# A change to a kernel

A Trainium2 kernel in Tile for eight cores. Each change is traced through the code before it is run; then its result is given, and at the end why.

## The inputs

From the reference program:

~~~python
D_MODEL = 1024
BATCH = 1
SEQ = 512
DEPTH = 1
DEC_BATCH = 1
DEC_SEQ = 1024
PAST_LEN = 128
N_MEM = 256
MIX_WIDTH = D_MODEL
RET_WIDTH = MIX_WIDTH // 2
RET_HEADS = 4
RET_HEAD_DIM = RET_WIDTH // RET_HEADS
RET_CHUNK = 128
SGU_WIDTH = MIX_WIDTH - RET_WIDTH
SGU_GROUPS = 4
SGU_GROUP_DIM = SGU_WIDTH // SGU_GROUPS
SGU_CHUNK = 128
XA_HEADS = 4
XA_HEAD_DIM = D_MODEL // XA_HEADS
D_FF = ((-(-8 * D_MODEL // 3)) + 255) // 256 * 256
W_IN_COLS = 4 * RET_WIDTH + 2 * SGU_WIDTH
ROPE_BASE = 10000.0
EPS = 1e-6
N_NORMS = 7
NORM_PRE_MIX, NORM_POST_MIX, NORM_PRE_XA, NORM_POST_XA, NORM_MEM, NORM_PRE_FFN, NORM_POST_FFN = range(N_NORMS)
kernel_name = "hybrid_retention_sgu_encoder"
_drawn_inputs = setup_float32
def setup_float32(seed: int = 0) -> dict:
    key = jax.random.key(0)
    ks = jax.random.split(key, 20)
    nrm = jax.random.normal
    f32 = jnp.float32
    base_lg = jnp.log(1.0 - 2.0 ** (-5.0 - jnp.arange(RET_HEADS, dtype=f32)))
    return {
        "x_prompt": nrm(ks[0], (BATCH, SEQ, D_MODEL), f32),
        "x_sample": nrm(ks[1], (DEC_BATCH, DEC_SEQ, D_MODEL), f32),
        "mem_prompt": nrm(ks[2], (BATCH, N_MEM, D_MODEL), f32),
        "mem_sample": nrm(ks[3], (DEC_BATCH, N_MEM, D_MODEL), f32),
        "norm_w": 1.0 + 0.05 * nrm(ks[4], (DEPTH, N_NORMS, D_MODEL), f32),
        "w_in": nrm(ks[5], (DEPTH, D_MODEL, W_IN_COLS), f32) * D_MODEL ** -0.5,
        "ret_log_gamma": base_lg[None, None, :] * jnp.exp(0.1 * nrm(ks[6], (DEPTH, 2, RET_HEADS), f32)),
        "ret_gn_w": 1.0 + 0.05 * nrm(ks[7], (DEPTH, RET_WIDTH), f32),
        "sgu_norm_w": 1.0 + 0.05 * nrm(ks[8], (DEPTH, SGU_WIDTH), f32),
        "sgu_w": nrm(ks[9], (DEPTH, SGU_GROUPS, SGU_CHUNK, SGU_CHUNK), f32) * SGU_CHUNK ** -0.5,
        "sgu_b": 1.0 + 0.1 * nrm(ks[10], (DEPTH, SGU_GROUPS, SGU_CHUNK), f32),
        "w_out": nrm(ks[11], (DEPTH, MIX_WIDTH, D_MODEL), f32) * MIX_WIDTH ** -0.5,
        "xa_wq": nrm(ks[12], (DEPTH, D_MODEL, D_MODEL), f32) * D_MODEL ** -0.5,
        "xa_wkv": nrm(ks[13], (DEPTH, D_MODEL, 2 * D_MODEL), f32) * D_MODEL ** -0.5,
        "xa_wo": nrm(ks[14], (DEPTH, D_MODEL, D_MODEL), f32) * D_MODEL ** -0.5,
        "ffn_w_gu": nrm(ks[15], (DEPTH, D_MODEL, 2 * D_FF), f32) * D_MODEL ** -0.5,
        "ffn_w_down": nrm(ks[16], (DEPTH, D_FF, D_MODEL), f32) * D_FF ** -0.5,
    }
def setup_float32(seed=0):
    import zlib
    import numpy as np
    out = dict(_drawn_inputs(seed))
    spreads = {}
    factors = {}
    for name, (base, spread) in spreads.items():
        noise = np.random.default_rng([zlib.crc32(name.encode()), seed]).standard_normal(out[name].shape)
        drawn = base * np.exp(spread * noise) if base else spread * noise
        out[name] = __import__('jax').numpy.asarray(drawn.astype(out[name].dtype))
    for name, factor in factors.items():
        out[name] = (out[name] * factor).astype(out[name].dtype)
    return out
def setup_inputs():
    return {k: jnp.asarray(v).astype(jnp.bfloat16) for k, v in setup_float32(0).items()}
~~~

## The kernel

This version passes the check below.

~~~python
import math
import numpy as np
import ml_dtypes
from concourse import bass, mybir
from concourse.kernels.custom_comms.operand import get_peer_info
from concourse.libnrt import ArmIdentity
F32 = mybir.dt.float32
BF16 = mybir.dt.bfloat16
ACT = mybir.ActivationFunctionType
OP = mybir.AluOpType
EPS = 1e-6
D = 1024
NFF = 22
GROUPS8 = [list(range(8))]
def input_shard_spec():
    return {
        "x_prompt": (None, ("core_a", "core_b"), None),
        "x_sample": (None, ("core_a", "core_b", "hbm"), None),
    }
def _tables():
    bf = ml_dtypes.bfloat16
    half = 64
    inv = (10000.0 ** (-np.arange(half, dtype=np.float32) / half)).astype(np.float32)
    cs = np.zeros((8, 128, 2, 192), np.float32)
    ex = np.zeros((8, 7, 192), np.int16)
    sel = np.zeros((8, 2, 7, 4), np.int16)
    for c in range(8):
        pos = np.concatenate([c * 128 + np.arange(128), c * 64 + np.arange(64)]).astype(np.float32)
        ang = inv[:, None] * pos[None, :]
        cs[c, :64, 0] = np.cos(ang)
        cs[c, 64:, 0] = np.cos(ang)
        cs[c, :64, 1] = -np.sin(ang)
        cs[c, 64:, 1] = np.sin(ang)
        for k in range(7):
            src = (c + k + 1) % 8
            for lo, n in ((0, 128), (128, 64)):
                i = np.arange(n)
                if src < c:
                    ex[c, k, lo:lo + n] = (i + 1) + n * (c - 1 - src)
                    sel[c, 0, k] = 1
                else:
                    ex[c, k, lo:lo + n] = (n - i) + n * (src - c - 1)
                    sel[c, 1, k] = 1
    j = np.arange(128)[:, None]
    i = np.arange(128)[None, :]
    dist = np.zeros((128, 2 * 128 + 3), np.float32)
    dist[:, 0:128] = np.maximum(i - j, 0)
    dist[:, 128:256] = np.maximum(j - i, 0)
    dist[:, 256] = 127 - np.arange(128)
    dist[:, 257] = np.maximum(63 - np.arange(128), 0)
    dist[:, 258] = np.arange(128)
    mats = np.zeros((128, 4, 128), np.float32)
    mats[:, 0] = np.eye(128)
    mats[:, 1] = np.roll(np.eye(128), 64, axis=0)
    mats[:, 2] = np.eye(128) - 1.0 / 128
    mats[:, 3] = 1.0 / 128
    return (cs.reshape(1024, 384).astype(bf), np.concatenate([ex.reshape(8, 1344), sel.reshape(8, 56)], 1), dist,
            mats.reshape(128, 512).astype(bf))
def kernel(tc, ins, outs):
    nc = tc.nc
    NOSYNC = mybir.DependencyInfo(mybir.DependencyClass.NoSync, mybir.DependencyReason.DATA)
    cs_d, ex_d, dist_d, mats_d = [
        nc.inline_tensor(a, name=n) for a, n in zip(_tables(), ("t_cs", "t_ex", "t_dist", "t_mats"))
    ]
    pid = nc.sync.partition_id()
    par = pid % 2
    pidp = nc.gpsimd.partition_id()
    parp = pidp % 2
    from contextlib import ExitStack
    st = ExitStack()
    with st:
        cpool = st.enter_context(tc.tile_pool(name="const", bufs=1))
        wpool = st.enter_context(tc.tile_pool(name="w", bufs=9))
        pmm = st.enter_context(tc.psum_pool(name="pmm", bufs=4))
        pms = st.enter_context(tc.psum_pool(name="pms", bufs=4))
        wk2 = st.enter_context(tc.tile_pool(name="wk2", bufs=2))
        mst = ExitStack()
        mixp = mst.enter_context(tc.tile_pool(name="mix", bufs=1))
        work = mixp
        def ct(shape, dt, name):
            return cpool.tile(shape, dt, name=name)
        def cm(shape, dt, name):
            return mixp.tile(shape, dt, name=name)
        def ps_mm():
            return pmm.tile([128, 512], F32, name="ps_mm")
        def ps_ms():
            return pms.tile([128, 512], F32, name="ps_ms")
        def ps_tb():
            return pms.tile([128, 1024], BF16, name="ps_ms")
        x_s = cm([128, D], BF16, "x_s")
        x_p = cm([128, D], BF16, "x_p")
        nc.sync.dma_start(out=x_s[:], in_=ins["x_sample"][0])
        nwr = ct([56, 128], BF16, "nwr")
        nc.scalar.dma_start(out=nwr[:], in_=ins["norm_w"][0].rearrange("n (t p) -> (n t) p", p=128))
        mats = ct([128, 4, 128], BF16, "mats")
        nc.scalar.dma_start(out=mats[:], in_=mats_d[:, :].rearrange("p (a b) -> p a b", a=4))
        ident, perm, cmat, ones128 = (mats[:, k, :] for k in range(4))
        nc.sync.dma_start(out=x_p[0:64], in_=ins["x_prompt"][0, bass.ds(par * 64, 64), :])
        nc.sync.dma_start(out=x_p[64:128], in_=ins["x_prompt"][0, bass.ds((1 - par) * 64, 64), :])
        cs = cm([128, 2, 192], BF16, "cs")
        nc.sync.dma_start(out=cs[:], in_=cs_d[bass.ds(pid * 128, 128), :].rearrange("p (a b) -> p a b", a=2))
        lgb = ct([128, 8], BF16, "lgb")
        nc.scalar.dma_start(out=lgb[:], in_=ins["ret_log_gamma"].rearrange("a d h -> (a d h)").partition_broadcast(128))
        dist = cm([128, 259], F32, "dist")
        nc.scalar.dma_start(out=dist[:], in_=dist_d[:, :])
        def wload(src, c0):
            t = wpool.tile([128, 8, 512], BF16, name="wt")
            for q in range(0, 8, 2):
                nc.sync.dma_start(out=t[:, q:q + 2, :], in_=src.rearrange("(t p) c -> p t c", p=128)[:, q:q + 2, c0:c0 + 512])
            return t
        win = ins["w_in"][0]
        w_k, w_v = wload(win, 512), wload(win, 1024)
        memT = cm([128, 8, 512], BF16, "memT")
        w_q = wload(win, 0)
        mem = wpool.tile([128, 4, D], BF16, name="wt")
        for a in range(4):
            nc.sync.dma_start(out=mem[:, a, :], in_=ins["mem_prompt" if a < 2 else "mem_sample"][0, (a % 2) * 128:(a % 2 + 1) * 128, :])
        wkv = cm([128, 2, 8, 128], BF16, "wkv")
        wkv_v = ins["xa_wkv"][0].rearrange("(t p) (two c) -> p two t c", p=128, two=2)
        for a in range(2):
            nc.sync.dma_start(out=wkv[:, a, :, :], in_=wkv_v[:, a, :, bass.ds(pid * 128, 128)])
        gnr = ct([4, 128], BF16, "gnr")
        nc.gpsimd.dma_start(out=gnr[:], in_=ins["ret_gn_w"][0].rearrange("(h p) -> h p", p=128))
        sgw = cm([128, 4, 128], BF16, "sgw")
        nc.gpsimd.dma_start(out=sgw[:], in_=ins["sgu_w"][0].rearrange("g p q -> p g q"))
        sgb = cm([128, 4, 128], BF16, "sgb")
        nc.gpsimd.dma_start(out=sgb[:], in_=ins["sgu_b"][0].rearrange("g p -> (g p)").partition_broadcast(128).rearrange("p (g i) -> p g i", g=4))
        snw = cm([128, 512], BF16, "snw")
        nc.gpsimd.dma_start(out=snw[:], in_=ins["sgu_norm_w"][0].partition_broadcast(128))
        ex = cm([128, 1400], mybir.dt.int16, "ex")
        nc.gpsimd.dma_start(out=ex[:], in_=ex_d[bass.ds(pidp, 1), :].rearrange("a b -> (a b)").partition_broadcast(128))
        sgwp = cm([64, 4, 128], BF16, "sgwp")
        sgv = ins["sgu_w"][0].rearrange("g p q -> p g q")
        nc.gpsimd.dma_start(out=sgwp[:, :, 0:64], in_=sgv[bass.ds(parp * 64, 64), :, bass.ds(parp * 64, 64)])
        nc.gpsimd.dma_start(out=sgwp[:, :, 64:128], in_=sgv[bass.ds(parp * 64, 64), :, bass.ds((1 - parp) * 64, 64)])
        sgbp = cm([128, 4, 64], BF16, "sgbp")
        for t in range(4):
            nc.gpsimd.dma_start(out=sgbp[:, t, :], in_=ins["sgu_b"][0, t, bass.ds(parp * 64, 64)].partition_broadcast(128))
        w_vs, w_u, w_g = [wload(win, c) for c in (2560, 2048, 1536)]
        w_o = [wload(ins["w_out"][0], c) for c in (0, 512)]
        w_xq = [wload(ins["xa_wq"][0], c) for c in (0, 512)]
        w_xo = [wload(ins["xa_wo"][0], c) for c in (0, 512)]
        ones1 = ct([128, 128], BF16, "ones1")
        nc.vector.memset(ones1[:], 1.0)
        epsb = ct([128, 3], F32, "epsb")
        for k, v in enumerate((D * EPS, 128 * EPS, -math.log(16.0))):
            nc.vector.memset(epsb[:, k:k + 1], v)
        wu = ps_ms()
        for _ in range(48):
            nc.tensor.matmul(wu[:, 0:128], ones1[:], ones1[:], start=True, stop=True)
        pt = ps_tb()
        nc.tensor.transpose(pt[:, 0:56], nwr[:], ident[0:56, 0:56])
        nw = ct([128, 7, 8], BF16, "nw")
        nc.vector.tensor_scalar(nw[:].rearrange("p a b -> p (a b)"), pt[:, 0:56], 32.0, None, OP.mult)
        lns = math.log(128.0 ** -0.5)
        I32 = mybir.dt.int32
        def rsqrt(src, eps, shape, out=None):
            p, c = shape
            v = wk2.tile([128, 4], F32, name="rq_v")[0:p, 0:c]
            nc.vector.tensor_scalar(v, src, eps, None, OP.add)
            y = wk2.tile([128, 4], F32, name="rq_y")[0:p, 0:c]
            nc.vector.tensor_scalar(y.bitcast(I32), v.bitcast(I32), -0.5, float(0x5F3759DF), OP.mult, OP.add)
            t = wk2.tile([128, 4], F32, name="rq_t")[0:p, 0:c]
            for it in range(2):
                nc.vector.scalar_tensor_tensor(t, v, -0.5, y, OP.mult, OP.mult)
                nc.vector.tensor_tensor(t, t, y, OP.mult)
                o = out if (it == 1 and out is not None) else y
                nc.vector.scalar_tensor_tensor(o, t, 1.5, y, OP.add, OP.mult)
            return o
        def act_rstd(src, out, tmp, k):
            i0 = nc.scalar.activation(tmp, src, ACT.Ln, bias=epsb[0:src.shape[0], k:k + 1])
            lnexp.append(i0)
            lnexp.append(nc.scalar.activation(out, tmp, ACT.Exp, scale=-0.5))
        lnexp = []
        exps = []
        p0 = nc.scalar.preload_act_table_set("natural_log_exp_and_others")
        def tok_rstd(ss, k):
            rl = wk2.tile([128, 4], F32, name="tn_rl")
            rs = wk2.tile([128, 4], F32, name="tn_rs")
            exps.append(nc.scalar.activation(rl[:, 0:k], ss, ACT.Ln, bias=epsb[:, 0:1]))
            exps.append(nc.scalar.activation(rs[:, 0:k], rl[:, 0:k], ACT.Exp, scale=-0.5))
            tc.add_manual_dep(exps[-2].ins, p0.ins.name, NOSYNC)
            return rs
        def tok_norm(x_ap):
            sq = work.tile([128, D], BF16, name="tn_sq")
            ss = wk2.tile([128, 1], F32, name="tn_ss")
            nc.scalar.activation(sq[:], x_ap, ACT.Square, accum_out=ss[:])
            rs = tok_rstd(ss[:], 1)
            xn = wk2.tile([128, D], BF16, name="tn_xn")
            nc.vector.tensor_scalar(xn[:], x_ap, rs[:, 0:1], None, OP.mult)
            return xn
        def transpose8(xn, out_ap, wcol):
            pt = ps_tb()
            for t in range(8):
                nc.tensor.transpose(pt[:, t * 128:(t + 1) * 128], xn[:, t * 128:(t + 1) * 128], ident)
            src = pt[:].rearrange("p (a b) -> p a b", a=8)
            if wcol is None:
                nc.scalar.copy(out_ap, src)
            else:
                hev.append(nc.vector.tensor_tensor(out_ap, src, nw[:, wcol, :].unsqueeze(2).to_broadcast([128, 8, 128]), OP.mult))
        NS = {0: 128, 1: 64}
        hev = []
        hT = {g: cm([128, 8, 128], BF16, f"hT{g}") for g in (0, 1)}
        def after(ins_, *firsts):
            for f in firsts:
                tc.add_manual_dep(ins_.ins, f.ins.name, NOSYNC)
            return ins_
        transpose8(tok_norm(x_s[:]), hT[0][:], 0)
        transpose8(tok_norm(x_p[:]), hT[1][:], 0)
        hx = list(hev)
        def proj_bank(wt_of, rhs_of, n, ntile, nk=8):
            ps = ps_mm()
            for t in range(ntile):
                for k in range(nk):
                    nc.tensor.matmul(ps[:, t * n:(t + 1) * n], wt_of(t, k), rhs_of(k), start=k == 0, stop=k == nk - 1)
            return ps
        def rope(ps, g, name, out=None):
            n = NS[g]
            lo = 0 if g == 0 else 128
            a = work.tile([128, 4, n], BF16, name=f"rp_a{g}")
            nc.scalar.copy(a[:].rearrange("p h i -> p (h i)"), ps[:, 0:4 * n])
            p2 = ps_ms()
            nc.tensor.matmul(p2[:, 0:4 * n], perm, a[:].rearrange("p h i -> p (h i)"), start=True, stop=True)
            cosb = cs[:, 0, lo:lo + n].unsqueeze(1).to_broadcast([128, 4, n])
            sinb = cs[:, 1, lo:lo + n].unsqueeze(1).to_broadcast([128, 4, n])
            t1 = work.tile([128, 4, n], BF16, name=f"rp_t{g}")
            nc.vector.tensor_tensor(t1[:], a[:], cosb, OP.mult)
            t2 = work.tile([128, 4, n], BF16, name=f"rp_u{g}")
            nc.vector.tensor_tensor(t2[:], p2[:, 0:4 * n].rearrange("p (h i) -> p h i", h=4), sinb, OP.mult)
            o = cm([128, 4, n], BF16, f"{name}{g}")[:] if out is None else out
            nc.vector.tensor_tensor(o, t1[:], t2[:], OP.add)
            return o
        lg = ct([128, 8], F32, "lg")
        nc.vector.tensor_copy(lg[:], lgb[:])
        dec = ct([128, 3, 4], F32, "dec")
        for r, dr in ((0, 0), (1, 0), (2, 1)):
            after(nc.vector.tensor_scalar(dec[:, r, :], lg[:, 4 * dr:4 * dr + 4], dist[:, 256 + r:257 + r], lns, OP.mult, OP.add), hx[1])
        exps.append(nc.scalar.activation(dec[:], dec[:], ACT.Exp))
        S_mine = cm([128, 2, 1024], BF16, "S_mine")
        S_all = cm([128, 7, 1024], BF16, "S_all")
        kr, vv, qr = {}, {}, {}
        for g in (0, 1):
            n = NS[g]
            kr[g] = rope(proj_bank(lambda t, k: w_k[:, k, t * 128:(t + 1) * 128], lambda k: hT[g][:, k, 0:n], n, 4), g, "kr")
            ps = ps_mm()
            for k in range(8):
                nc.tensor.matmul(ps[0:n, :], hT[g][:, k, 0:n], w_v[:, k, :], start=k == 0, stop=k == 7)
            vv[g] = cm([n, 512], BF16, f"vv{g}")
            nc.scalar.copy(vv[g][:], ps[0:n, :])
            pt = ps_tb()
            for h in range(4):
                nc.tensor.transpose(pt[0:n, h * 128:(h + 1) * 128], kr[g][:, h, :], ident)
            for dr in (0, 1):
                row = (2 if dr else g)
                kd = work.tile([n, 4, 128], BF16, name=f"kd{g}{dr}")
                kvd = nc.vector.tensor_tensor(kd[:], pt[0:n, 0:512].rearrange("p (h d) -> p h d", h=4),
                                              dec[0:n, row, :].unsqueeze(2).to_broadcast([n, 4, 128]), OP.mult)
                ps = ps_ms()
                for h in range(4):
                    nc.tensor.matmul(ps[:, h * 128:(h + 1) * 128], kd[:, h, :], vv[g][:, h * 128:(h + 1) * 128],
                                     start=True, stop=True)
                nc.scalar.copy(S_mine[:, dr, g * 512:(g + 1) * 512], ps[:])
        mixT = {g: ct([128, 8, NS[g]], BF16, f"mixT{g}") for g in (0, 1)}
        sdT, qd = {}, {}
        qrm = cm([128, 4, 192], BF16, "qrm")
        for g in (0, 1):
            lo = 128 * g
            qr[g] = rope(proj_bank(lambda t, k: w_q[:, k, t * 128:(t + 1) * 128], lambda k: hT[g][:, k, 0:NS[g]], NS[g], 4), g, "qr",
                         out=qrm[:, :, lo:lo + NS[g]])
        kv_all = ct([128, 8, 1024], BF16, "kv_all")
        with tc.collective(replica_groups=GROUPS8, shared_outs=[S_all[:], kv_all[:]], sems=2) as cc:
            recv, recv_kv = cc.sems
            phys = {}
            for k in range(128):
                a = ArmIdentity(k, n=128)
                phys[a.logical] = a.pa
            for arm in tc.SwitchCoreId([mybir.EngineType.Pool]):
                me = arm.logical % 8
                base = arm.logical - me
                for k in range(1, 8):
                    r = (me + k) % 8
                    peer = get_peer_info(arm.pa, phys[base + r])
                    dr = 0 if r > me else 1
                    slot = (me - r) % 8 - 1
                    cc.remote_dma(S_all[:, slot, :], S_mine[:, dr, :], remote_sem=recv,
                                  pid=peer.peer_pid, routing_id=peer.peer_routing_id,
                                  dma_engine_mask=peer.peer_dma_mask)
            wkw = cm([128, 2, 8, 128], BF16, "wkw")
            for a in range(2):
                nc.vector.tensor_tensor(wkw[:, a], wkv[:, a], nw[:, 4, :].unsqueeze(2).to_broadcast([128, 8, 128]), OP.mult)
            ssm = wk2.tile([128, 4], F32, name="ssm")
            for a in range(4):
                sq = work.tile([128, D], BF16, name="tn_sq")
                nc.scalar.activation(sq[:], mem[:, a, :], ACT.Square, accum_out=ssm[:, a:a + 1])
            rsm = tok_rstd(ssm[:], 4)
            for a in range(4):
                xn = wk2.tile([128, D], BF16, name="tn_xn")
                nc.vector.tensor_scalar(xn[:], mem[:, a, :], rsm[:, a:a + 1], None, OP.mult)
                pt = ps_tb()
                for t in range(8):
                    nc.tensor.transpose(pt[:, t * 128:(t + 1) * 128], xn[:, t * 128:(t + 1) * 128], ident)
                src = pt[:].rearrange("p (a b) -> p a b", a=8)
                nc.scalar.copy(memT[:, 0:4, a * 128:(a + 1) * 128], src[:, 0:4])
                nc.vector.tensor_copy(memT[:, 4:8, a * 128:(a + 1) * 128], src[:, 4:8])
            kv_mine = cm([128, 1024], BF16, "kv_mine")
            pk = ps_mm()
            for t in range(8):
                nc.tensor.matmul(pk[:], wkw[:, 0, t, :], memT[:, t, :], start=t == 0, stop=t == 7)
            nc.scalar.copy(kv_mine[:, 0:512], pk[:])
            pv = ps_mm()
            for a in range(4):
                for t in range(8):
                    nc.tensor.matmul(pv[:, a * 128:(a + 1) * 128], memT[:, t, a * 128:(a + 1) * 128], wkw[:, 1, t, :],
                                     start=t == 0, stop=t == 7)
            nc.scalar.copy(kv_mine[:, 512:1024], pv[:])
            inc = cc.remote_dma_broadcast_einops(kv_all[:], kv_mine[:], remote_sem=recv_kv, repeat="R p f -> S p R f")
            cc.wait_inc(recv, 3 * 16 + 4 * 8, acquire=[S_all[:]], expected_ns=9000)
            cc.wait_inc(recv_kv, inc, acquire=[kv_all[:]])
        dt_arg = work.tile([128, 4, 128], F32, name="dt_arg")
        DT = cm([128, 4, 128], BF16, "DT")
        for h in range(4):
            after(nc.vector.tensor_scalar(dt_arg[:, h, :], dist[:, 0:128], lg[:, h:h + 1], lns, OP.mult, OP.add), kvd)
            nc.vector.scalar_tensor_tensor(dt_arg[:, h, :], dist[:, 128:256], lg[:, 4 + h:5 + h], dt_arg[:, h, :], OP.mult, OP.add)
        exps.append(nc.scalar.activation(DT[:], dt_arg[:], ACT.Exp))
        pt = ps_tb()
        nc.tensor.transpose(pt[:, 0:4], gnr[:], ident[0:4, 0:4])
        gnw = ct([128, 4], F32, "gnw")
        nc.vector.tensor_scalar(gnw[:], pt[:, 0:4], 0.5 * 128.0 ** 0.5, None, OP.mult)
        lsel = ct([128, 2, 7, 4], F32, "lsel")
        for d_ in range(2):
            after(nc.vector.tensor_tensor(lsel[:, d_], ex[:, 1344 + 28 * d_:1372 + 28 * d_].rearrange("p (k h) -> p k h", k=7),
                                          lg[:, 4 * d_:4 * d_ + 4].unsqueeze(1).to_broadcast([128, 7, 4]), OP.mult), kvd)
        nc.vector.tensor_tensor(lsel[:, 0], lsel[:, 0], lsel[:, 1], OP.add)
        Gall = cm([128, 7, 4, 192], BF16, "Gall")
        for k in range(7):
            for h in range(4):
                exps.append(nc.scalar.activation(Gall[:, k, h, :], ex[:, k * 192:(k + 1) * 192], ACT.Exp, scale=lsel[:, 0, k, h:h + 1]))
        G = {0: Gall[:, :, :, 0:128], 1: Gall[:, :, :, 128:192]}
        sgT = {0: cm([128, 4, 128], BF16, "sgT_s"), 1: cm([128, 4, 64], BF16, "sgT_p")}
        pt = ps_tb()
        for g in range(4):
            nc.tensor.transpose(pt[:, g * 128:(g + 1) * 128], sgw[:, g, :], ident)
        nc.vector.tensor_copy(sgT[0][:].rearrange("p a b -> p (a b)"), pt[:, 0:512])
        pt = ps_tb()
        for g in range(4):
            nc.tensor.transpose(pt[:, g * 64:(g + 1) * 64], sgwp[:, g, :], ident[0:64, 0:64])
        nc.vector.tensor_copy(sgT[1][:].rearrange("p a b -> p (a b)"), pt[:, 0:256])
        for g in (0, 1):
            n = NS[g]
            ps = ps_ms()
            for h in range(4):
                nc.tensor.matmul(ps[0:n, h * n:(h + 1) * n], kr[g][:, h, :], qr[g][:, h, :], start=True, stop=True)
            sdT[g] = cm([n, 4, n], BF16, f"sdT{g}")
            nc.vector.tensor_tensor(sdT[g][:], ps[0:n, 0:4 * n].rearrange("p (h i) -> p h i", h=4), DT[0:n, :, 0:n], OP.mult)
            qd[g] = G[g]
        xT = {}
        for g, x in ((0, x_s), (1, x_p)):
            n = NS[g]
            xT[g] = ct([128, 8, n], BF16, f"xT{g}")
            pt = ps_tb()
            for t in range(8):
                nc.tensor.transpose(pt[:, t * n:(t + 1) * n], x[0:n, t * 128:(t + 1) * 128], ident[0:n, 0:n])
            nc.scalar.copy(xT[g][:].rearrange("p a b -> p (a b)"), pt[:, 0:8 * n])
        gel = []
        for g in (0, 1):
            n = NS[g]
            ps = ps_mm()
            for k in range(8):
                nc.tensor.matmul(ps[:], hT[g][:, k, :], w_vs[:, k, :], start=k == 0, stop=k == 7)
            vg = work.tile([128, 512], BF16, name="vg")
            gel.append(nc.scalar.activation(vg[:], ps[:], ACT.Gelu_apprx_tanh))
            bs = wk2.tile([128, 6], F32, name="bs")
            nc.vector.bn_stats(bs[:], vg[:])
            mv = wk2.tile([128, 2], F32, name="mv")
            nc.vector.bn_aggr(mv[:], bs[:])
            rs = rsqrt(mv[:, 1:2], EPS, (128, 1))
            vn = work.tile([128, 512], BF16, name="vn")
            nc.vector.tensor_scalar(vn[:], vg[:], mv[:, 0:1], rs, OP.subtract, OP.mult)
            vw = work.tile([128, 512], BF16, name="vw")
            nc.vector.tensor_tensor(vw[:], vn[:], snw[:], OP.mult)
            ps = proj_bank(lambda t, k: w_u[:, k, t * 128:(t + 1) * 128], lambda k: hT[g][:, k, 0:n], n, 4)
            ug = work.tile([128, 4, n], BF16, name=f"ug{g}")
            gel.append(nc.scalar.activation(ug[:].rearrange("p h i -> p (h i)"), ps[:, 0:4 * n], ACT.Gelu_apprx_tanh))
            p2 = ps_ms()
            bb = sgb if g == 0 else sgbp
            for t in range(4):
                nc.tensor.matmul(p2[:, t * n:(t + 1) * n], vw[:, t * 128:(t + 1) * 128], sgT[g][:, t, :], start=True, stop=True)
            spb = work.tile([128, 4, n], BF16, name=f"spb{g}")
            nc.vector.tensor_tensor(spb[:], p2[:, 0:4 * n].rearrange("p (h i) -> p h i", h=4), bb[:], OP.add)
            nc.vector.tensor_tensor(mixT[g][:, 4:8, :], spb[:], ug[:], OP.mult)
        for k in range(7):
            nc.vector.tensor_tensor(Gall[:, k], Gall[:, k], qrm[:], OP.mult)
        sgl = {}
        for g in (0, 1):
            n = NS[g]
            ps = proj_bank(lambda t, k: w_g[:, k, t * 128:(t + 1) * 128], lambda k: hT[g][:, k, 0:n], n, 4)
            th = work.tile([128, 4, n], BF16, name=f"th{g}")
            gel.append(nc.scalar.activation(th[:].rearrange("p h i -> p (h i)"), ps[:, 0:4 * n], ACT.Tanh, scale=0.5))
            sg = work.tile([128, 4, n], BF16, name=f"sg{g}")
            nc.vector.scalar_tensor_tensor(sg[:].rearrange("p h i -> p (h i)"), th[:].rearrange("p h i -> p (h i)"), 1.0,
                                           ps[:, 0:4 * n], OP.add, OP.mult)
            sgl[g] = cm([128, 4, n], BF16, f"sgl{g}")
            nc.vector.tensor_tensor(sgl[g][:], sg[:], gnw[:].unsqueeze(2).to_broadcast([128, 4, n]), OP.mult)
        NS2 = ((0, 128), (1, 64))
        rp, yy, pcs, rr = {}, {}, {}, {}
        for g, n in NS2:
            ps = rp[g] = ps_ms()
            for h in range(4):
                nc.tensor.matmul(ps[:, h * n:(h + 1) * n], vv[g][:, h * 128:(h + 1) * 128], sdT[g][:, h, :], start=True, stop=False)
                for k in range(7):
                    nc.tensor.matmul(ps[:, h * n:(h + 1) * n], S_all[:, k, g * 512 + h * 128:g * 512 + (h + 1) * 128],
                                     qd[g][:, k, h, :], start=False, stop=k == 6)
            y = yy[g] = work.tile([128, 4 * n], BF16, name=f"y{g}")
            nc.scalar.copy(y[:], ps[:, 0:4 * n])
        ysqs = {}
        for g, n in NS2:
            pc = pcs[g] = ps_ms()
            nc.tensor.matmul(pc[:, 0:4 * n], cmat, yy[g][:], start=True, stop=True)
            ysqs[g] = work.tile([128, 4 * n], BF16, name=f"ysq{g}")
            nc.scalar.activation(ysqs[g][:], pc[:, 0:4 * n], ACT.Square)
        for g, n in NS2:
            pv = ps_ms()
            nc.tensor.matmul(pv[:, 0:4 * n], ones1[:], ysqs[g][:], start=True, stop=True)
            yl = work.tile([128, 4 * n], F32, name=f"yl{g}")
            yr = work.tile([128, 4 * n], BF16, name=f"yr{g}")
            act_rstd(pv[:, 0:4 * n], yr[:], yl[:], 1)
            yn = work.tile([128, 4 * n], BF16, name=f"yn{g}")
            nc.vector.tensor_tensor(yn[:], pcs[g][:, 0:4 * n], yr[:], OP.mult)
            nc.vector.tensor_tensor(mixT[g][:, 0:4, :].rearrange("p h i -> p (h i)"), yn[:],
                                    sgl[g][:].rearrange("p h i -> p (h i)"), OP.mult)
        mst.close()
        late = st.enter_context(tc.tile_pool(name="late", bufs=1, reuse_waits="tile"))
        wpool2 = st.enter_context(tc.tile_pool(name="w2", bufs=2, reuse_waits="tile"))
        w_gu = []
        guv = ins["ffn_w_gu"][0].rearrange("(t p) (two c) -> p t two c", p=128, two=2)
        for c in range(11):
            if c < 5 or c > 8:
                t = wpool.tile([128, 8, 2, 256], BF16, name="wt")[:]
            else:
                if c % 2 == 1:
                    t2 = wpool2.tile([128, 2, 8, 2, 256], BF16, name="wt2")
                t = t2[:, (c + 1) % 2]
            for a in range(2):
                for q in (0, 4):
                    nc.sync.dma_start(out=t[:, q:q + 4, a, :], in_=guv[:, q:q + 4, a, c * 256:(c + 1) * 256])
            w_gu.append(t)
        w_dn = []
        dnv = ins["ffn_w_down"][0].rearrange("(t p) c -> p t c", p=128)
        for c in range(6):
            n = min(4, 22 - 4 * c)
            t = wpool.tile([128, 4, 1024], BF16, name="wt")
            for q in range(n):
                nc.sync.dma_start(out=t[:, q, :], in_=dnv[:, 4 * c + q, :])
            w_dn.append(t)
        SUBS = [(0, 0), (0, 64), (1, 0)]
        def post_mm(src_of, wt_of, n, key, wpost, korder=None):
            mw = late.tile([128, 8, n], BF16, name=f"mw{key}")
            sq = late.tile([128, 8, n], BF16, name=f"sq{key}")
            if korder is None:
                ps = proj_bank(wt_of, src_of, n, 8, 8)
            else:
                ps = ps_mm()
                for i, k in enumerate(korder):
                    for t in range(8):
                        nc.tensor.matmul(ps[:, t * n:(t + 1) * n], wt_of(t, k), src_of(k), start=i == 0 and t == 0,
                                         stop=i == 7, skip_group_check=True)
            nc.scalar.activation(sq[:].rearrange("p a b -> p (a b)"), ps[:], ACT.Square)
            nc.vector.tensor_tensor(mw[:], ps[:].rearrange("p (a b) -> p a b", a=8),
                                    nw[:, wpost, :].unsqueeze(2).to_broadcast([128, 8, n]), OP.mult)
            return mw, sq
        def post_res(mw, sq, n, key, xprev, tag):
            pr = ps_ms()
            for t in range(8):
                nc.tensor.matmul(pr[:, 0:n], ones1[:], sq[:, t, :], start=t == 0, stop=t == 7)
            rl = late.tile([128, n], F32, name=f"rl{key}")
            rs = late.tile([128, n], BF16, name=f"rs{key}")
            act_rstd(pr[:, 0:n], rs[:], rl[:], 0)
            nc.vector.tensor_tensor(mw[:], mw[:], rs[:].unsqueeze(1).to_broadcast([128, 8, n]), OP.mult)
            xo = late.tile([128, 8, n], BF16, name=f"x_{tag}{key}")
            nc.vector.tensor_tensor(xo[:], mw[:], xprev, OP.add)
            return xo
        def pre_w(x, n, key, wpre, out, sq=None):
            nc.vector.tensor_tensor(out, x[:], nw[:, wpre, :].unsqueeze(2).to_broadcast([128, 8, n]), OP.mult)
            if sq is None:
                sq = late.tile([128, 8, n], BF16, name=f"sq{key}")[:]
            nc.scalar.activation(sq, x[:], ACT.Square)
            return sq
        def w512(ws):
            return lambda t, k: ws[t // 4][:, k, (t % 4) * 128:(t % 4 + 1) * 128]
        def chain_after(first, befores):
            for b_ in befores:
                tc.add_manual_dep(first.ins, b_.ins.name, NOSYNC)
        n = 64
        x1, x2 = {}, {}
        hm = late.tile([128, 8, 192], BF16, name="hm")
        act = late.tile([128, NFF, 192], BF16, name="act")
        qxs, rscs, pes, pm, sqs, xws = {}, {}, {}, {}, {}, {}
        def scores(g):
            blk = 1 - g
            m_ = NS[g]
            qx, rc = qxg[g], rcg[g]
            mx = late.tile([m_, 4], F32, name=f"mx{g}")
            nb = late.tile([m_, 4], F32, name=f"nb{g}")
            sm = late.tile([m_, 4], F32, name=f"sm{g}")
            pe = peg[g] = late.tile([m_, 4, 256], BF16, name=f"pe{g}")
            for hp in range(2):
                ps = ps_ms()
                for hh in range(2):
                    h = 2 * hp + hh
                    for e in range(2):
                        nc.tensor.matmul(ps[0:m_, hh * 256:(hh + 1) * 256], qx[:, 2 * h + e, :],
                                         kv_all[:, 2 * h + e, blk * 256:(blk + 1) * 256], start=e == 0, stop=e == 1)
                hs = slice(2 * hp, 2 * hp + 2)
                nc.vector.reduce_max(mx[:, hs], ps[0:m_, :].rearrange("p (a b) -> p a b", a=2), axis=mybir.AxisListType.X)
                nc.vector.tensor_scalar(nb[:, hs], mx[:, hs], rc[:, 1:2], -1.0, OP.mult, OP.mult)
                for hh in range(2):
                    h = 2 * hp + hh
                    lnexp.append(nc.scalar.activation(pe[:, h, :], ps[0:m_, hh * 256:(hh + 1) * 256], ACT.Exp, bias=nb[:, h:h + 1],
                                                      scale=rc[:, 1:2], accum_out=sm[:, h:h + 1]))
                nc.vector.reciprocal(sm[:, hs], sm[:, hs])
                for hh in range(2):
                    h = 2 * hp + hh
                    nc.vector.tensor_scalar(pe[:, h, :], pe[:, h, :], sm[:, h:h + 1], None, OP.mult)
        def transp(g):
            m_ = NS[g]
            ptt = ps_tb()
            pT = pTg[g] = late.tile([128, 8, m_], BF16, name=f"pT{g}")
            for hp in range(2):
                for c in range(4 * hp, 4 * hp + 4):
                    nc.tensor.transpose(ptt[:, c * m_:(c + 1) * m_], peg[g][:, c // 2, (c % 2) * 128:(c % 2 + 1) * 128], ident[0:m_, 0:m_])
                nc.vector.tensor_copy(pT[:, 4 * hp:4 * hp + 4, :].rearrange("p a b -> p (a b)"), ptt[:, 4 * hp * m_:(4 * hp + 4) * m_])
        def attend(s_):
            g, lo = SUBS[s_]
            blk = 1 - g
            ps = ps_mm()
            for te in range(8):
                for m in range(2):
                    c0 = 512 + (blk * 2 + m) * 128
                    nc.tensor.matmul(ps[:, te * n:(te + 1) * n], kv_all[:, te, c0:c0 + 128], pTg[g][:, (te // 2) * 2 + m, lo:lo + n],
                                     start=m == 0, stop=m == 1)
            ox = late.tile([128, 8, n], BF16, name=f"ox{s_}")
            nc.scalar.copy(ox[:].rearrange("p a b -> p (a b)"), ps[:])
            pes[s_] = ox
        qxg = {g: late.tile([128, 8, NS[g]], BF16, name=f"qx{g}") for g in (0, 1)}
        rcg = {g: late.tile([NS[g], 2], F32, name=f"rc{g}") for g in (0, 1)}
        sqg = {g: late.tile([128, 8, NS[g]], BF16, name=f"sqg{g}") for g in (0, 1)}
        peg, pTg = {}, {}
        def pre_stat_col(g):
            m_ = NS[g]
            pr = ps_ms()
            for t in range(8):
                nc.tensor.matmul(pr[0:m_, 0:1], sqg[g][:, t, :], ones1[:, 0:1], start=t == 0, stop=t == 7)
            rc = rcg[g]
            lnexp.append(nc.scalar.activation(rc[:, 0:1], pr[0:m_, 0:1], ACT.Ln, bias=epsb[0:m_, 0:1]))
            lnexp.append(nc.scalar.activation(rc[:, 1:2], rc[:, 0:1], ACT.Exp, scale=-0.5, bias=epsb[0:m_, 2:3]))
        def pre_apply(s_):
            pr = ps_ms()
            for t in range(8):
                nc.tensor.matmul(pr[:, 0:n], ones1[:], sqs[s_][:, t, :], start=t == 0, stop=t == 7)
            rl = late.tile([128, n], F32, name=f"rl{s_}")
            rs = late.tile([128, n], BF16, name=f"rs{s_}")
            act_rstd(pr[:, 0:n], rs[:], rl[:], 0)
            nc.vector.tensor_tensor(hm[:, :, s_ * n:(s_ + 1) * n], xws[s_][:], rs[:].unsqueeze(1).to_broadcast([128, 8, n]), OP.mult)
        def finish_sub(s_, which, xprev, wpre):
            x = post_res(*pm[s_], n, s_, xprev, "a" if which == 1 else "b")
            xw = xws[s_] = late.tile([128, 8, n], BF16, name=f"xw{s_}")
            g, lo = SUBS[s_]
            sqs[s_] = pre_w(x, n, s_, wpre, xw[:], sqg[g][:, :, lo:lo + n] if which == 1 else None)
            return x
        def out_mm(s_):
            g, lo = SUBS[s_]
            pm[s_] = post_mm(lambda k: mixT[g][:, k, lo:lo + n], w512(w_o), n, s_, 1, korder=(4, 5, 6, 7, 0, 1, 2, 3))
        def wq_mm(s_):
            ps = proj_bank(w512(w_xq), lambda k: xws[s_][:, k, :], n, 8)
            g, lo = SUBS[s_]
            nc.scalar.copy(qxg[g][:, :, lo:lo + n], ps[:].rearrange("p (a b) -> p a b", a=8))
        def wo_mm(s_):
            pm[s_] = post_mm(lambda k: pes[s_][:, k, :], w512(w_xo), n, s_, 3)
        ORD = (2, 0, 1)
        for s_ in ORD:
            out_mm(s_)
        for s_ in ORD:
            g, lo = SUBS[s_]
            x1[s_] = finish_sub(s_, 1, xT[g][:, :, lo:lo + n], 2)
        wq_mm(2)
        pre_stat_col(1)
        scores(1)
        wq_mm(0)
        wq_mm(1)
        pre_stat_col(0)
        scores(0)
        transp(1)
        attend(2)
        wo_mm(2)
        transp(0)
        attend(0)
        attend(1)
        x2[2] = finish_sub(2, 2, x1[2][:], 5)
        wo_mm(0)
        wo_mm(1)
        pre_apply(2)
        x2[0] = finish_sub(0, 2, x1[0][:], 5)
        x2[1] = finish_sub(1, 2, x1[1][:], 5)
        pre_apply(0)
        pre_apply(1)
        silus = []
        for c, lo, nn in [(0, 128, 64), (1, 128, 64), (0, 0, 64), (0, 64, 64), (1, 0, 64), (1, 64, 64)] + [(c, 0, 192) for c in range(2, 11)]:
            if True:
                pg, pu = ps_mm(), ps_mm()
                for a, ps in ((0, pg), (1, pu)):
                    for t in range(2):
                        for k in range(8):
                            nc.tensor.matmul(ps[:, t * nn:(t + 1) * nn], w_gu[c][:, k, a, t * 128:(t + 1) * 128],
                                             hm[:, k, lo:lo + nn], start=k == 0, stop=k == 7)
                sg = wk2.tile([128, 2, 192], BF16, name="fsg")
                silus.append(nc.scalar.activation(sg[:, :, 0:nn], pg[:, 0:2 * nn].rearrange("p (a b) -> p a b", a=2), ACT.Silu))
                nc.vector.tensor_tensor(act[:, 2 * c:2 * c + 2, lo:lo + nn], sg[:, :, 0:nn],
                                        pu[:, 0:2 * nn].rearrange("p (a b) -> p a b", a=2), OP.mult)
        p1 = nc.scalar.preload_act_table_set("natural_log_exp_and_others")
        for i_ in exps:
            for j_ in gel:
                tc.add_manual_dep(j_.ins, i_.ins.name, NOSYNC)
        for i_ in gel:
            tc.add_manual_dep(p1.ins, i_.ins.name, NOSYNC)
        for i_ in lnexp:
            tc.add_manual_dep(i_.ins, p1.ins.name, NOSYNC)
        p2 = nc.scalar.preload_act_table_set("silu_and_others")
        for i_ in lnexp:
            tc.add_manual_dep(p2.ins, i_.ins.name, NOSYNC)
        for i_ in silus:
            tc.add_manual_dep(i_.ins, p2.ins.name, NOSYNC)
        p3 = nc.scalar.preload_act_table_set("natural_log_exp_and_others")
        for i_ in silus:
            tc.add_manual_dep(p3.ins, i_.ins.name, NOSYNC)
        lnexp.clear()
        xb = late.tile([128, 8, 128], BF16, name="xb")
        for s_ in (0, 1):
            nc.vector.tensor_copy(xb[:, :, s_ * 64:(s_ + 1) * 64], x2[s_][:])
        obs = [wpool2.tile([128, 8, 1024], BF16, name="wt2")[0:nn] for nn in (128, 64)]
        with tc.collective(replica_groups=GROUPS8, shared_outs=obs, sems=2) as cc:
            for g, lo, nn, xp in ((0, 0, 128, xb), (1, 128, 64, x2[2])):
                key = f"f{g}"
                mw = late.tile([128, 8, nn], BF16, name=f"mw{key}")
                sq = late.tile([128, 8, nn], BF16, name=f"sq{key}")
                per = 512 // nn
                for b in range(8 // per):
                    ps = proj_bank(lambda t, k: w_dn[k // 4][:, k % 4, (b * per + t) * 128:(b * per + t + 1) * 128],
                                   lambda k: act[:, k, lo:lo + nn], nn, per, NFF)
                    nc.scalar.activation(sq[:, b * per:(b + 1) * per, :].rearrange("p a b -> p (a b)"), ps[:], ACT.Square)
                    nc.vector.tensor_tensor(mw[:, b * per:(b + 1) * per, :], ps[:].rearrange("p (a b) -> p a b", a=per),
                                            nw[:, 6, b * per:(b + 1) * per].unsqueeze(2).to_broadcast([128, per, nn]), OP.mult)
                fin = post_res(mw, sq, nn, key, xp[:], "c")
                for i_ in lnexp:
                    tc.add_manual_dep(i_.ins, p3.ins.name, NOSYNC)
                lnexp.clear()
                om = late.tile([nn, 1024], BF16, name=f"om{g}")
                pt = ps_tb()
                for t in range(8):
                    nc.tensor.transpose(pt[0:nn, t * 128:(t + 1) * 128], fin[:, t, :], ident)
                nc.scalar.copy(om[:], pt[0:nn, :])
                nc.sync.dma_start(out=outs[1 - g][0, 0:nn, :], in_=om[:])
                ob = obs[g]
                ov = outs[1 - g][0].rearrange("(r p) f -> p r f", r=8)
                for arm in tc.SwitchCoreId([mybir.EngineType.Pool]):
                    me = arm.logical % 8
                    if me == 0:
                        cc.wait_entry_barrier(synchronizes=[])
                        cc.wait_inc(cc.sems[g], 3 * 16 + 4 * 8, acquire=[ob])
                        nc.gpsimd.dma_start(out=ov[:, 1:8, :], in_=ob[:, 1:8, :])
                    else:
                        peer = get_peer_info(arm.pa, phys[arm.logical - me])
                        cc.remote_dma(ob[:, me, :], om[:], remote_sem=cc.sems[g], pid=peer.peer_pid,
                                      routing_id=peer.peer_routing_id, dma_engine_mask=peer.peer_dma_mask)
~~~

## The check

Each version is built for the chip and then run in the instruction-level simulator with its race detector on. The run must end, and the outputs must be finite and agree with the reference within bounds. A version can fail by a data race, a semaphore race, a deadlock, NaN or inf, wrong values, a read of memory that it has not written, or a refusal by the build. The simulator fills memory that was never written with NaN and refuses most reads of bytes that still belong to an earlier tile. Tile gives a tile its slot at its first write; tiles of one tag take their slots in the order in which the code first writes them, while other ready work may be reordered; a deadlock over slots is found when the kernel is built.

## Change 1, to the kernel above

~~~diff
--- before.py
+++ after.py
@@ -146,7 +146,7 @@
         for k, v in enumerate((D * EPS, 128 * EPS, -math.log(16.0))):
             nc.vector.memset(epsb[:, k:k + 1], v)
         wu = ps_ms()
-        for _ in range(48):
+        for _ in range(64):
             nc.tensor.matmul(wu[:, 0:128], ones1[:], ones1[:], start=True, stop=True)
         pt = ps_tb()
         nc.tensor.transpose(pt[:, 0:56], nwr[:], ident[0:56, 0:56])
@@ -362,34 +362,30 @@
                 nc.tensor.transpose(pt[:, t * n:(t + 1) * n], x[0:n, t * 128:(t + 1) * 128], ident[0:n, 0:n])
             nc.scalar.copy(xT[g][:].rearrange("p a b -> p (a b)"), pt[:, 0:8 * n])
         gel = []
+        vgs, mvs, ugs = {}, wk2.tile([128, 2, 2], F32, name="mvs"), {}
         for g in (0, 1):
-            n = NS[g]
             ps = ps_mm()
             for k in range(8):
                 nc.tensor.matmul(ps[:], hT[g][:, k, :], w_vs[:, k, :], start=k == 0, stop=k == 7)
-            vg = work.tile([128, 512], BF16, name="vg")
+            vg = vgs[g] = work.tile([128, 512], BF16, name=f"vg{g}")
             gel.append(nc.scalar.activation(vg[:], ps[:], ACT.Gelu_apprx_tanh))
             bs = wk2.tile([128, 6], F32, name="bs")
             nc.vector.bn_stats(bs[:], vg[:])
-            mv = wk2.tile([128, 2], F32, name="mv")
-            nc.vector.bn_aggr(mv[:], bs[:])
-            rs = rsqrt(mv[:, 1:2], EPS, (128, 1))
-            vn = work.tile([128, 512], BF16, name="vn")
-            nc.vector.tensor_scalar(vn[:], vg[:], mv[:, 0:1], rs, OP.subtract, OP.mult)
-            vw = work.tile([128, 512], BF16, name="vw")
+            nc.vector.bn_aggr(mvs[:, g, :], bs[:])
+        rs = rsqrt(mvs[:, :, 1], EPS, (128, 2))
+        vws = {}
+        for g in (0, 1):
+            vn = work.tile([128, 512], BF16, name=f"vn{g}")
+            nc.vector.tensor_scalar(vn[:], vgs[g][:], mvs[:, g, 0:1], rs[:, g:g + 1], OP.subtract, OP.mult)
+            vw = vws[g] = work.tile([128, 512], BF16, name=f"vw{g}")
             nc.vector.tensor_tensor(vw[:], vn[:], snw[:], OP.mult)
-            ps = proj_bank(lambda t, k: w_u[:, k, t * 128:(t + 1) * 128], lambda k: hT[g][:, k, 0:n], n, 4)
-            ug = work.tile([128, 4, n], BF16, name=f"ug{g}")
-            gel.append(nc.scalar.activation(ug[:].rearrange("p h i -> p (h i)"), ps[:, 0:4 * n], ACT.Gelu_apprx_tanh))
-            p2 = ps_ms()
-            bb = sgb if g == 0 else sgbp
-            for t in range(4):
-                nc.tensor.matmul(p2[:, t * n:(t + 1) * n], vw[:, t * 128:(t + 1) * 128], sgT[g][:, t, :], start=True, stop=True)
-            spb = work.tile([128, 4, n], BF16, name=f"spb{g}")
-            nc.vector.tensor_tensor(spb[:], p2[:, 0:4 * n].rearrange("p (h i) -> p h i", h=4), bb[:], OP.add)
-            nc.vector.tensor_tensor(mixT[g][:, 4:8, :], spb[:], ug[:], OP.mult)
         for k in range(7):
             nc.vector.tensor_tensor(Gall[:, k], Gall[:, k], qrm[:], OP.mult)
+        for g in (0, 1):
+            n = NS[g]
+            ps = proj_bank(lambda t, k: w_u[:, k, t * 128:(t + 1) * 128], lambda k: hT[g][:, k, 0:n], n, 4)
+            ug = ugs[g] = work.tile([128, 4, n], BF16, name=f"ug{g}")
+            gel.append(nc.scalar.activation(ug[:].rearrange("p h i -> p (h i)"), ps[:, 0:4 * n], ACT.Gelu_apprx_tanh))
         sgl = {}
         for g in (0, 1):
             n = NS[g]
@@ -412,6 +408,14 @@
                                      qd[g][:, k, h, :], start=False, stop=k == 6)
             y = yy[g] = work.tile([128, 4 * n], BF16, name=f"y{g}")
             nc.scalar.copy(y[:], ps[:, 0:4 * n])
+        for g, n in NS2:
+            p2 = ps_ms()
+            bb = sgb if g == 0 else sgbp
+            for t in range(4):
+                nc.tensor.matmul(p2[:, t * n:(t + 1) * n], vws[g][:, t * 128:(t + 1) * 128], sgT[g][:, t, :], start=True, stop=True)
+            spb = work.tile([128, 4, n], BF16, name=f"spb{g}")
+            nc.vector.tensor_tensor(spb[:], p2[:, 0:4 * n].rearrange("p (h i) -> p h i", h=4), bb[:], OP.add)
+            nc.vector.tensor_tensor(mixT[g][:, 4:8, :], spb[:], ugs[g][:], OP.mult)
         ysqs = {}
         for g, n in NS2:
             pc = pcs[g] = ps_ms()
@@ -576,46 +580,58 @@
             nc.scalar.copy(qxg[g][:, :, lo:lo + n], ps[:].rearrange("p (a b) -> p a b", a=8))
         def wo_mm(s_):
             pm[s_] = post_mm(lambda k: pes[s_][:, k, :], w512(w_xo), n, s_, 3)
-        ORD = (2, 0, 1)
-        for s_ in ORD:
-            out_mm(s_)
-        for s_ in ORD:
+        silus = []
+        def ffn(c, lo, nn):
+            pg, pu = ps_mm(), ps_mm()
+            for a, ps in ((0, pg), (1, pu)):
+                for t in range(2):
+                    for k in range(8):
+                        nc.tensor.matmul(ps[:, t * nn:(t + 1) * nn], w_gu[c][:, k, a, t * 128:(t + 1) * 128],
+                                         hm[:, k, lo:lo + nn], start=k == 0, stop=k == 7)
+            sg = wk2.tile([128, 2, 192], BF16, name="fsg")
+            silus.append(nc.scalar.activation(sg[:, :, 0:nn], pg[:, 0:2 * nn].rearrange("p (a b) -> p a b", a=2), ACT.Silu))
+            nc.vector.tensor_tensor(act[:, 2 * c:2 * c + 2, lo:lo + nn], sg[:, :, 0:nn],
+                                    pu[:, 0:2 * nn].rearrange("p (a b) -> p a b", a=2), OP.mult)
+        def fin1(s_):
             g, lo = SUBS[s_]
             x1[s_] = finish_sub(s_, 1, xT[g][:, :, lo:lo + n], 2)
+        out_mm(2)
+        out_mm(0)
+        fin1(2)
+        out_mm(1)
         wq_mm(2)
+        fin1(0)
         pre_stat_col(1)
+        fin1(1)
         scores(1)
         wq_mm(0)
         wq_mm(1)
         pre_stat_col(0)
+        transp(1)
         scores(0)
-        transp(1)
         attend(2)
         wo_mm(2)
         transp(0)
+        x2[2] = finish_sub(2, 2, x1[2][:], 5)
         attend(0)
         attend(1)
-        x2[2] = finish_sub(2, 2, x1[2][:], 5)
         wo_mm(0)
+        pre_apply(2)
         wo_mm(1)
-        pre_apply(2)
         x2[0] = finish_sub(0, 2, x1[0][:], 5)
+        ffn(0, 128, 64)
         x2[1] = finish_sub(1, 2, x1[1][:], 5)
+        ffn(1, 128, 64)
         pre_apply(0)
+        ffn(2, 128, 64)
         pre_apply(1)
-        silus = []
-        for c, lo, nn in [(0, 128, 64), (1, 128, 64), (0, 0, 64), (0, 64, 64), (1, 0, 64), (1, 64, 64)] + [(c, 0, 192) for c in range(2, 11)]:
-            if True:
-                pg, pu = ps_mm(), ps_mm()
-                for a, ps in ((0, pg), (1, pu)):
-                    for t in range(2):
-                        for k in range(8):
-                            nc.tensor.matmul(ps[:, t * nn:(t + 1) * nn], w_gu[c][:, k, a, t * 128:(t + 1) * 128],
-                                             hm[:, k, lo:lo + nn], start=k == 0, stop=k == 7)
-                sg = wk2.tile([128, 2, 192], BF16, name="fsg")
-                silus.append(nc.scalar.activation(sg[:, :, 0:nn], pg[:, 0:2 * nn].rearrange("p (a b) -> p a b", a=2), ACT.Silu))
-                nc.vector.tensor_tensor(act[:, 2 * c:2 * c + 2, lo:lo + nn], sg[:, :, 0:nn],
-                                        pu[:, 0:2 * nn].rearrange("p (a b) -> p a b", a=2), OP.mult)
+        ffn(3, 128, 64)
+        for c in range(4):
+            ffn(c, 0, 64)
+        for c in range(4):
+            ffn(c, 64, 64)
+        for c in range(4, 11):
+            ffn(c, 0, 192)
         p1 = nc.scalar.preload_act_table_set("natural_log_exp_and_others")
         for i_ in exps:
             for j_ in gel:
~~~

### Trace

1. Hunks in order.
   - Warm-up matmuls go from 48 to 64, all into `wu`, tag `ps_ms`.
   - In the SGU block, `vg`, `vn` and `vw` (pool `mixp`, bufs=1) become `vg0/vg1`, `vn0/vn1` and `vw0/vw1`. The wk2 tile `mv` becomes `mvs` [128,2,2]. One `rsqrt` covers both groups. The `ug` projection moves after the `Gall` multiply.
   - The `p2`/`spb`/`mixT[4:8]` work moves after the `rp` loop.
   - In the late phase, `ffn` becomes a function, `silus` is created earlier, the order of out/fin/wq/scores/transp/attend/pre_apply changes, and chunks c=0..3 run in three column pieces.

2. Warm-up. Each of the 64 matmuls has `start=True, stop=True` and rewrites columns 0:128 of one bank. `ones1` is set by `memset` first. Nothing else changes here.

3. Are the `rsqrt` operands legal? `mvs[:, :, 1]` is [128,2] with a step of two fp32, and `v`, `y`, `t` are `[0:128, 0:2]` of [128,4] tiles. `bn_aggr(mvs[:, g, :], bs[:])` fills g=0 and g=1 before the `tensor_scalar` that reads both. The returned `y` gives `rs[:, g:g+1]`, which is [128,1] F32, as is `mvs[:, g, 0:1]`. The Trainium skill's Vector engine page requires two pointer scalars to share a dtype, and both are F32. `y` keeps its slot until the second `vn`, and no later `rsqrt` call exists to reuse the tag.

4. Does every moved name have a writer? `vws[g]` is written in the second SGU loop and `ugs[g]` in the loop after the `Gall` multiply, both before the moved `p2` loop. `sgT` is earlier. `mixT[g][:, 4:8, :]` is written before `out_mm`, whose `korder` starts at k=4. Tile orders that read after the write.

5. PSUM in the mix phase. The `ps_ms` first writes are rp0, rp1, p2_0, p2_1, pc0, pc1, pv0, pv1 over four slots. rp is freed by `nc.scalar.copy(y...)`, and p2 by the `spb` add. pc0, pc1, pv0 and pv1 then fit together while `yn` waits on `act_rstd`. For `ps_mm` the order is vs0, vs1, u0, u1, g0, g1. g0 needs vs0's Gelu, which waits on `exps`; those need no `ps_mm` bank written after vs0. That closes the slot question.

6. Could the early `ffn` calls deadlock? Silu waits on `p2`, which waits on every `lnexp`, including those of `finish_sub(1, 2, ...)`, `pre_apply(0)` and `pre_apply(1)`. `ffn(0,128,64)` and `ffn(1,128,64)` hold all four `ps_mm` banks until Silu, so `ffn(2,128,64)` has no bank. The remaining `lnexp` producers take `pr = ps_ms()` instead, and their `ps_mm` users (`wo_mm(0)`, `wo_mm(1)`) come before the first `ffn`. Different tags may be reordered, so `pre_apply(1)` can run past the stalled chunk. No cycle appears. `fsg` is first written by the Silu, so it holds nothing earlier.

7. Late data. `fin1(2)` precedes `wq_mm(2)` and `pre_stat_col(1)`. `fin1(0)` and `fin1(1)` precede `pre_stat_col(0)`. `scores(1)` precedes `transp(1)`, and `scores(0)` precedes `transp(0)`. `x2[2]` uses `pm[2]` after `wo_mm(2)`. `pre_apply(2)` writes `hm` columns 128:192 before `ffn(0,128,64)`; columns 0:128 are written before the later pieces. `act` rows 0..7 receive pieces 0:64, 64:128 and 128:192, and rows 8..21 receive 0:192, so all 22×192 columns are filled.

8. Does the SBUF still fit? The three duplicated tags each add 128×4×2 = 1024 bytes, 3072 in all. The total is near the limit, so it is added in bytes per partition, each tile padded to 32 bytes.
   - `w`: 9 × 8192 = 73728.
   - `const`: the small tiles (nwr 256, mats 1024, lgb 32, gnr 256, ones1 256, epsb 32, nw 128, lg 32, dec 64) make 2080. mixT 3072, kv_all 16384, gnw 32, lsel 224 and xT 3072 bring it to 24864.
   - `wk2`: rq 96, tn_rl/rs 64, tn_ss 32, tn_xn 2048, ssm 32, bs 32, mv or mvs 32, fsg 768, which is 3104; two buffers make 6208.

9. The `mix` pool before the change.
   - Inputs: x_s/x_p 4096, cs 768, dist 1056, memT 8192, wkv 4096, sgw/sgb/snw 3072, ex 2816, sgwp 1024, sgbp 512, subtotal 25632.
   - tn_sq 2048, hT 4096, rope scratch 4608, kr 1536, S_mine 4096, S_all 14336, vv 2048, kd 4096, qrm 1536: 64032.
   - wkw 4096, kv_mine 2048, dt_arg 2048, DT 1024, Gall 10752, sgT 1536, sdT 1536: 87072.
   - vg/vn/vw 3072, ug 1536, spb 1536, th 1536, sg 1536, sgl 1536: 97824.
   - y 1536, ysq 1536, yl 3072, yr 1536, yn 1536: 107040.

   Old total: 73728 + 24864 + 6208 + 107040 = 211840.

10. The Trainium skill's SBUF page gives 224 KiB active less 16 KiB of descriptor scratch, about 208 KiB, or 212992 bytes. The old total leaves 1152 bytes, consistent with a kernel that builds. The new one is 214912, which is 1920 over. Does anything give space back? `mixp` closes only at `mst.close()`, after all these tags are used. `vg` and `vn` carry distinct names per group, so bufs=1 gives each its own slot. Removing `mv` is offset by `mvs`, 32 bytes each. No removed tile returns 1920 bytes.

11. The late phase is smaller: `late` is about 61 KB and `w2` 32768, less together than `mix`, so the peak is in the mix phase.

12. Weighing. Ordering, slots, shapes and coverage close in steps 3 to 7. The one open fault is space: three new 1024-byte slots against a margin of 1152 bytes, met at build before any instruction runs. The uncertainty is whether the build's limit is exactly 212992 bytes. The forecast is a refusal for lack of SBUF in the `mix` pool.

Verdict before the run: the build refuses it (chance of passing: 27 in 100).

### Result

The version was refused by the build.

~~~text
ValueError: Not enough space for pool "mix" with 107.53125 kb per partition, max_allocated=0 in MemoryType.SB. There was 105.5 kb per partition left
Pool allocated at kernel.py:86
~~~

## Trying a fix

Step 10 found this fault. The message puts `mix` at 107.53125 kb against 105.5 kb left, so 2080 bytes per partition must go. Sharing one `vn` saves 1024, and writing `vw` over the dead `vg` saves 2048; neither alone is enough.

~~~diff
--- before.py
+++ after.py
@@ -376,7 +376,7 @@
         vws = {}
         for g in (0, 1):
-            vn = work.tile([128, 512], BF16, name=f"vn{g}")
+            vn = work.tile([128, 512], BF16, name="vn")
             nc.vector.tensor_scalar(vn[:], vgs[g][:], mvs[:, g, 0:1], rs[:, g:g + 1], OP.subtract, OP.mult)
-            vw = vws[g] = work.tile([128, 512], BF16, name=f"vw{g}")
+            vw = vws[g] = vgs[g]
             nc.vector.tensor_tensor(vw[:], vn[:], snw[:], OP.mult)
         for k in range(7):
~~~

The pool loses 3072 bytes and needs 104.53125 kb of 105.5 kb, so 992 bytes stay free. Each `vg` is last read by its `bn_stats` and its own `vn`, both before the overwrite, and the second `vn` waits only for the first multiply. The risk left is a fault behind the refusal, in the reordered late phase with `ffn` chunks waiting on `p2`; steps 5 to 7 find no cycle there. Chance of passing: 82 in 100.

The patched version passed the check.

The run confirms that the build accepts the smaller pool and that the check finds nothing behind the refusal; the patched version was not run on a chip. The patch cures the fault and keeps the whole reordering. It gives up any overlap of the two `vn` tiles and the Gelu results after use. "waits only for the first multiply" is too narrow: the second `vn` also needs `vg1`, `mvs` and `rs`. Doing both steps in place in `vg` would also fit.

## Why change 1 failed

The deciding rule comes from the message and from the code's tags: under `bufs=1` each distinct name owns a slot until `mst.close()`, and the pool's slots must fit in the space that the earlier pools leave. Before the change both groups shared `vg`, `vn` and `vw`, so step 9's 107040 bytes stood against 105.5 × 1024 = 108032. Sharing the three slots kept the pool 992 bytes under that limit.

On a chip. The build refuses this version, so no program exists and nothing reaches a chip.

The trace in hindsight. The forecast was right. Steps 8 to 10 decided it: step 9's 107040 plus 3072 is exactly the pool size in the message. Step 10 is false in "which is 1920 over": 110112 − 108032 is 2080. Its "The old total leaves 1152 bytes" should be 992, and step 12 repeats the false figure in "against a margin of 1152 bytes". Step 8's 73728 + 24864 + 6208 recount correctly, so 160 of the assumed 212992 bytes are not explained by the printed tiles; the message does not say why. The result settles step 12's doubt about the limit: less was left than 212992 less those three pools. The refused build could not test steps 5 and 6, but the patched version keeps that order of work and passed, so no deadlock was hidden there.

To carry over. When a change renames one tile per loop trip in a `bufs=1` pool, add each new name's bytes per partition to that pool's total, take off those of the name it replaces, and compare with the space left by the pools opened before it, keeping some allowance for bytes that the printed tiles do not show.
